# Wider slabs for the second half of the attention-gate modulation: two 512-column parts in place of four 256-column parts, with a separate bank for the final row-to-column step

A Trainium2 kernel in Tile, reviewed for correctness before it was run.

## The reference

~~~python
import jax, jax.numpy as jnp
from jax import lax
import numpy as np
D_MODEL = 2048
BATCH = 1
SEQ = 128
DEPTH = 1
DEC_BATCH = 1
DEC_SEQ = 256
PAST_LEN = 128
GRID_W = 64
MLSTM_WIDTH = D_MODEL // 2
N_HEADS = 8
HEAD_DIM = MLSTM_WIDTH // N_HEADS
POOL_WIDTH = D_MODEL - MLSTM_WIDTH
POOL_WINDOWS = (2, 4, 8, 16)
N_POOL_GROUPS = len(POOL_WINDOWS)
POOL_GROUP_DIM = POOL_WIDTH // N_POOL_GROUPS
N_GATES = 4
PROJ_WIDTH = 4 * MLSTM_WIDTH + N_GATES * N_HEADS + POOL_WIDTH
D_FF = 4 * D_MODEL
CHUNK = 128
N_MOD = 6
EPS = 1e-6
kernel_name = "hymba_mlstm_pool_flow_step"
def _rmsnorm(x, w):
    xf = x.astype(jnp.float32)
    xf = xf * lax.rsqrt(jnp.mean(xf * xf, axis=-1, keepdims=True) + EPS)
    return (xf * w.astype(jnp.float32)).astype(x.dtype)
def _adaln(cond, ada_w, ada_b):
    mod = jax.nn.silu(cond) @ ada_w + ada_b
    return mod.reshape(cond.shape[0], N_MOD, D_MODEL)
def _mlstm_scan(q, k, v, li, lf, C0, n0, m0):
    B, T, H, Dh = q.shape
    nc = T // CHUNK
    def to_chunks(a):
        a = a.reshape((B, nc, CHUNK, H) + a.shape[3:])
        return jnp.moveaxis(a, (1, 3), (0, 2))
    mask = jnp.tril(jnp.ones((CHUNK, CHUNK), dtype=bool))
    def step(carry, xs):
        C, n, m = carry
        qc, kc, vc, lic, lfc = xs
        b = jnp.cumsum(lfc, axis=-1)
        dmat = jnp.where(mask, b[..., :, None] - b[..., None, :] + lic[..., None, :], -jnp.inf)
        m_inter = b + m[..., None]
        m_t = jnp.maximum(m_inter, jnp.max(dmat, axis=-1))
        s = jnp.einsum('bhtd,bhsd->bhts', qc, kc) * jnp.exp(dmat - m_t[..., None])
        g = jnp.exp(m_inter - m_t)
        num = g[..., None] * jnp.einsum('bhtd,bhde->bhte', qc, C) + jnp.einsum('bhts,bhse->bhte', s, vc)
        den = g * jnp.einsum('bhtd,bhd->bht', qc, n) + jnp.sum(s, axis=-1)
        h = num / jnp.maximum(jnp.abs(den), jnp.exp(-m_t))[..., None]
        b_last = b[..., -1]
        decay = b_last[..., None] - b + lic
        m_new = jnp.maximum(b_last + m, jnp.max(decay, axis=-1))
        wk = kc * jnp.exp(decay - m_new[..., None])[..., None]
        g_state = jnp.exp(b_last + m - m_new)
        C_new = g_state[..., None, None] * C + jnp.einsum('bhsd,bhse->bhde', wk, vc)
        n_new = g_state[..., None] * n + jnp.sum(wk, axis=2)
        return (C_new, n_new, m_new), h
    (C, n, m), h = lax.scan(step, (C0, n0, m0),
                            (to_chunks(q), to_chunks(k), to_chunks(v), to_chunks(li), to_chunks(lf)))
    h = jnp.moveaxis(h, (0, 2), (1, 3)).reshape(B, T, H, Dh)
    return h, C, n, m
def _mlstm_bidir(q, k, v, gates, C0, n0, m0):
    li_f = gates[:, :, 0]
    lf_f = jax.nn.log_sigmoid(gates[:, :, 1])
    li_b = gates[:, :, 2]
    lf_b = jax.nn.log_sigmoid(gates[:, :, 3])
    rev = lambda a: jnp.flip(a, axis=1)
    h_f, Cf, nf, mf = _mlstm_scan(q, k, v, li_f, lf_f, C0[:, 0], n0[:, 0], m0[:, 0])
    h_b, Cb, nb, mb = _mlstm_scan(rev(q), rev(k), rev(v), rev(li_b), rev(lf_b), C0[:, 1], n0[:, 1], m0[:, 1])
    h = h_f + rev(h_b)
    return h, jnp.stack([Cf, Cb], axis=1), jnp.stack([nf, nb], axis=1), jnp.stack([mf, mb], axis=1)
def _centred_pool_minus_self(x, window):
    L = x.shape[-2]
    xf = x.astype(jnp.float32)
    cs = jnp.cumsum(xf, axis=-2)
    cs = jnp.concatenate([jnp.zeros_like(cs[..., :1, :]), cs], axis=-2)
    t = jnp.arange(L)
    lo = jnp.maximum(t - window // 2, 0)
    hi = jnp.minimum(t + window // 2, L)
    total = jnp.take(cs, hi, axis=-2) - jnp.take(cs, lo, axis=-2)
    mean = total / (hi - lo).astype(jnp.float32)[:, None]
    return (mean - xf).astype(x.dtype)
def _pool_mixer(u, pool_w, pool_scale, grid_w):
    B, L, _ = u.shape
    if grid_w is not None:
        rows = L // grid_w
        u = u.reshape(B, rows, grid_w, POOL_WIDTH)
    groups = [_centred_pool_minus_self(u[..., gi * POOL_GROUP_DIM:(gi + 1) * POOL_GROUP_DIM], w)
              for gi, w in enumerate(POOL_WINDOWS)]
    p = jnp.stack(groups, axis=-2)
    y = jnp.einsum('...gc,gcd->...gd', p, pool_w).reshape(B, L, POOL_WIDTH)
    return y * pool_scale
def _layer(x, mod, C0, n0, m0, w_in, gate_bias, mlstm_norm_w, pool_w, pool_scale, w_out, norm_w, w1, w2, grid_w):
    B, T, _ = x.shape
    shift_a, scale_a, gate_a, shift_f, scale_f, gate_f = [mod[:, i][:, None, :] for i in range(N_MOD)]
    h = _rmsnorm(x, norm_w[0]) * (1 + scale_a) + shift_a
    proj = h @ w_in
    M = MLSTM_WIDTH
    q, k, v, o, g, u = jnp.split(proj, [M, 2 * M, 3 * M, 4 * M, 4 * M + N_GATES * N_HEADS], axis=-1)
    f32 = jnp.float32
    q = q.reshape(B, T, N_HEADS, HEAD_DIM).astype(f32) * (HEAD_DIM ** -0.5)
    k = k.reshape(B, T, N_HEADS, HEAD_DIM).astype(f32)
    v = v.reshape(B, T, N_HEADS, HEAD_DIM).astype(f32)
    gates = g.reshape(B, T, N_GATES, N_HEADS).astype(f32) + gate_bias.astype(f32)
    hm, C, n, m = _mlstm_bidir(q, k, v, gates, C0.astype(f32), n0.astype(f32), m0.astype(f32))
    hm = _rmsnorm(hm, mlstm_norm_w.reshape(N_HEADS, HEAD_DIM)).astype(x.dtype)
    hm = hm.reshape(B, T, M) * jax.nn.sigmoid(o)
    hp = _pool_mixer(u, pool_w, pool_scale, grid_w)
    mix = jnp.concatenate([hm, hp], axis=-1) @ w_out
    x = x + gate_a * _rmsnorm(mix, norm_w[1])
    h = _rmsnorm(x, norm_w[2]) * (1 + scale_f) + shift_f
    y = jnp.square(jax.nn.relu(h @ w1)) @ w2
    x = x + gate_f * _rmsnorm(y, norm_w[3])
    return x, C, n, m
def setup_inputs(seed: int = 0) -> dict:
    key = jax.random.key(seed)
    ks = jax.random.split(key, 20)
    nrm = jax.random.normal
    f32 = jnp.float32
    x_prompt = nrm(ks[0], (BATCH, SEQ, D_MODEL), f32)
    x_sample = nrm(ks[1], (DEC_BATCH, DEC_SEQ, D_MODEL), f32)
    c = nrm(ks[2], (DEC_BATCH, D_MODEL), f32)
    state_C = 0.5 * nrm(ks[3], (DEC_BATCH, DEPTH, 2, N_HEADS, HEAD_DIM, HEAD_DIM), f32)
    state_n = 0.5 * nrm(ks[4], (DEC_BATCH, DEPTH, 2, N_HEADS, HEAD_DIM), f32)
    state_m = 0.5 * nrm(ks[5], (DEC_BATCH, DEPTH, 2, N_HEADS), f32)
    c_ctx = nrm(ks[6], (D_MODEL,), f32)
    w_in = nrm(ks[7], (DEPTH, D_MODEL, PROJ_WIDTH), f32) * D_MODEL ** -0.5
    ib = 0.1 * nrm(ks[8], (DEPTH, 2, N_HEADS), f32)
    fb = jnp.linspace(3.0, 6.0, N_HEADS, dtype=f32) + 0.1 * nrm(ks[9], (DEPTH, 2, N_HEADS), f32)
    gate_bias = jnp.stack([ib[:, 0], fb[:, 0], ib[:, 1], fb[:, 1]], axis=1)
    mlstm_norm_w = 1.0 + 0.1 * nrm(ks[10], (DEPTH, MLSTM_WIDTH), f32)
    pool_w = nrm(ks[11], (DEPTH, N_POOL_GROUPS, POOL_GROUP_DIM, POOL_GROUP_DIM), f32) * POOL_GROUP_DIM ** -0.5
    pool_scale = 1.0 + 0.1 * nrm(ks[12], (DEPTH, POOL_WIDTH), f32)
    w_out = nrm(ks[13], (DEPTH, MLSTM_WIDTH + POOL_WIDTH, D_MODEL), f32) * (MLSTM_WIDTH + POOL_WIDTH) ** -0.5
    ada_w = nrm(ks[14], (DEPTH, D_MODEL, N_MOD * D_MODEL), f32) * (0.5 * D_MODEL ** -0.5)
    ada_b = 0.02 * nrm(ks[15], (DEPTH, N_MOD * D_MODEL), f32)
    norm_w = 1.0 + 0.1 * nrm(ks[16], (DEPTH, 4, D_MODEL), f32)
    w1 = nrm(ks[17], (DEPTH, D_MODEL, D_FF), f32) * D_MODEL ** -0.5
    w2 = nrm(ks[18], (DEPTH, D_FF, D_MODEL), f32) * D_FF ** -0.5
    return {"x_prompt": x_prompt, "x_sample": x_sample, "c": c,
            "state_C": state_C, "state_n": state_n, "state_m": state_m,
            "c_ctx": c_ctx, "w_in": w_in, "gate_bias": gate_bias, "mlstm_norm_w": mlstm_norm_w,
            "pool_w": pool_w, "pool_scale": pool_scale, "w_out": w_out,
            "ada_w": ada_w, "ada_b": ada_b, "norm_w": norm_w, "w1": w1, "w2": w2}
def reference(x_prompt, x_sample, c, state_C, state_n, state_m, c_ctx, w_in, gate_bias, mlstm_norm_w,
              pool_w, pool_scale, w_out, ada_w, ada_b, norm_w, w1, w2):
    B = x_prompt.shape[0]
    yp = x_prompt
    ys = x_sample
    new_C, new_n, new_m = [], [], []
    for layer in range(DEPTH):
        params = (w_in[layer], gate_bias[layer], mlstm_norm_w[layer], pool_w[layer], pool_scale[layer],
                  w_out[layer], norm_w[layer], w1[layer], w2[layer])
        mod_ctx = _adaln(c_ctx[None, :], ada_w[layer], ada_b[layer])
        C0 = jnp.zeros((B, 2, N_HEADS, HEAD_DIM, HEAD_DIM), jnp.float32)
        n0 = jnp.zeros((B, 2, N_HEADS, HEAD_DIM), jnp.float32)
        m0 = jnp.zeros((B, 2, N_HEADS), jnp.float32)
        yp, Cc, nc_, mc = _layer(yp, mod_ctx, C0, n0, m0, *params, None)
        new_C.append(Cc)
        new_n.append(nc_)
        new_m.append(mc)
        mod_lat = _adaln(c, ada_w[layer], ada_b[layer])
        ys, _, _, _ = _layer(ys, mod_lat, state_C[:, layer], state_n[:, layer], state_m[:, layer], *params, GRID_W)
    new_state_C = jnp.stack(new_C, axis=1)
    new_state_n = jnp.stack(new_n, axis=1)
    new_state_m = jnp.stack(new_m, axis=1)
    return (yp, ys, new_state_C, new_state_n, new_state_m)
_drawn_inputs = setup_inputs
def setup_inputs(seed=0):
    import zlib
    import numpy as np
    out = dict(_drawn_inputs(seed))
    spreads = {}
    factors = {'state_C': 5.431, 'state_n': 8.0, 'state_m': 8.0, 'mlstm_norm_w': 3.875}
    for name, (base, spread) in spreads.items():
        noise = np.random.default_rng([zlib.crc32(name.encode()), seed]).standard_normal(out[name].shape)
        drawn = base * np.exp(spread * noise) if base else spread * noise
        out[name] = __import__('jax').numpy.asarray(drawn.astype(out[name].dtype))
    for name, factor in factors.items():
        out[name] = (out[name] * factor).astype(out[name].dtype)
    return out
~~~

## The kernel before

This version passed the check below.

Parts that the change does not touch are left out, as marked.

~~~python
from contextlib import ExitStack
import concourse.bass as bass
import concourse.tile as tile
from concourse import mybir
from concourse._compat import with_exitstack
F32 = mybir.dt.float32
F32R = mybir.dt.float32r
AF = mybir.ActivationFunctionType
ALU = mybir.AluOpType
AX = mybir.AxisListType
P = 128
D = 2048
KT = D // P
NTOK = 384
NH = 8
M = 1024
DFF = 8192
EPS = 1e-6
WINDOWS = (2, 4, 8, 16)
GROUPS = ((0, 128), (128, 384))
C_ID, C_ONE, C_SEL, C_U, C_NU, C_L, C_NL, C_PC, C_PL = 0, 1, 2, 3, 4, 5, 6, 7, 11
N_CST = 15
N_SLOT = 55
N_W = 4
N_ADA = 4
N_E = 1
XT_AT = 0
ADA_STEPS = (4, 0, 4, 0, 0)
X_ORDER = "tatatatattaatabata"
N_X = 4
RATE_GF = 0.4
RATE_GS = 0.25
S_FIRST, S_LAST, N_LAST = 1, 6, 2
LAG = 4
RATES = (1.5, 1.3, 1.3)
GATE_AT = 1, 6, 10
# ... lines 37 to 43 left out
):
    nc = tc.nc
    w_in, w_out, w1, w2, ada_w = w_in[0], w_out[0], w1[0], w2[0], ada_w[0]
    const = ctx.enter_context(tc.tile_pool(name="const", bufs=1))
    wp = ctx.enter_context(tc.tile_pool(name="wp", bufs=3))
    slots = ctx.enter_context(tc.tile_pool(name="slots", bufs=N_SLOT))
    ada_scope = ExitStack()
    adap = ada_scope.enter_context(tc.tile_pool(name="adap", bufs=1, side="right"))
    psum = ctx.enter_context(tc.tile_pool(name="psum", bufs=8, space=bass.MemoryType.PSUM))
    dram = ctx.enter_context(tc.tile_pool(name="dram", bufs=1, space=bass.MemoryType.DRAM))
    def slot(name, dt=F32):
        return slots.tile([P, 386], dt, tag="t", name=name)
    def bank(name):
        return psum.tile([P, 512], F32, tag="ps", name=name)
    cst = const.tile([P, 3, P], F32, name="cst")
    cs_src = consts.rearrange("p (n q) -> p n q", q=P)
    ident = cst[:, C_ID, :]
    ones = cst[:, C_ONE, :]
    cc = const.tile([P, 2, 16], F32, name="cc")
    vp_scope, pre_scope = ExitStack(), ExitStack()
    vp = vp_scope.enter_context(tc.tile_pool(name="vp", bufs=1))
    pre = pre_scope.enter_context(tc.tile_pool(name="pre", bufs=1))
    prm = pre.tile([P, 2, P], F32, name="prm")
    masks = vp.tile([P, N_CST - 3, P], F32, name="masks")
    nc.scalar.dma_start(cc[:, 0, :], c_ctx.rearrange("(p j) -> p j", j=16))
    nc.scalar.dma_start(cc[:, 1, :], c[0].rearrange("(p j) -> p j", j=16))
    nc.scalar.dma_start(cst[:, 0:3], cs_src[:, 0:3])
    vsb = [vp.tile([P, NH, 129], F32, name=f"v{i}") for i in range(3)]
    gsb = vp.tile([P, 3, 32], F32, name="gsb")
    x_tok = [pre.tile([P, D], F32, tag=f"x{i}", name=f"xtok{i}") for i in range(3)]
    for t, src in zip(x_tok, (x_prompt[0], x_sample[0, 0:128], x_sample[0, 128:256])):
        nc.sync.dma_start(t, src)
    nc.scalar.dma_start(prm[0:96, 1, :], ada_b[0].rearrange("(r p) -> r p", p=P))
    nc.scalar.dma_start(prm[0:64, 0, :], norm_w[0].rearrange("i (k p) -> (i k) p", p=P))
    nc.scalar.dma_start(prm[64:72, 0, :], mlstm_norm_w[0].rearrange("(k p) -> k p", p=P))
    nc.scalar.dma_start(prm[72:80, 0, :], pool_scale[0].rearrange("(k p) -> k p", p=P))
    gbias = const.tile([P, 32], F32, name="gbias")
    nc.gpsimd.dma_start(gbias, gate_bias[0].rearrange("g h -> (g h)").partition_broadcast(P))
    mprev = const.tile([40, 3], F32, name="mprev")
# ... lines 83 to 85 left out
    mhalf = const.tile([P, 8], F32, name="mhalf")
# ... lines 87 to 89 left out
    cT = adap.tile([P, 16, 38], F32, name="cT")
    nc.vector.memset(cT, 0.0)
    sg = const.tile([P, 2, 16], F32, name="sg")
    nc.scalar.activation(sg, cc, AF.Exp, scale=-1.0)
    nc.vector.tensor_scalar(sg, sg, 1.0, None, op0=ALU.add)
    nc.vector.reciprocal(sg, sg)
    nc.vector.tensor_tensor(sg, cc, sg, op=ALU.mult)
    nc.vector.tensor_copy(cT[:, :, 6:8], sg.rearrange("p g j -> p j g"))
    prmT = const.tile([P, 176], F32, name="prmT")
    nw = prmT[:, 0:64].rearrange("p (i k) -> p i k", k=KT)
# ... lines 100 to 102 left out
    def load_w(pieces, name, n=1024, after=(), later=None):
        raw = wp.tile([P, 1024], F32, tag="raw", name=f"raw_{name}", bufs=3)
        a = pieces[0][1].shape[1]
        rv = raw[:, 0:n].rearrange("p (a b) -> p a b", a=a)
        for off, src in pieces:
            load_w.ins = nc.sync.dma_start(rv[:, :, off:off + src.shape[2]], src).ins
        hi = wp.tile([P, 1024], F32R, tag="hi", name=f"hi_{name}", bufs=N_W)
        lo = wp.tile([P, 1024], F32R, tag="lo", name=f"lo_{name}", bufs=N_W)
        with ExitStack() as es:
            for ins in after:
                es.enter_context(tc.issue_after(ins))
            nc.scalar.activation(hi[:, 0:n], raw[:, 0:n], AF.Copy)
            low = lambda: nc.vector.tensor_tensor(lo[:, 0:n], raw[:, 0:n], hi[:, 0:n].bitcast(F32), op=ALU.subtract)
            if later is None:
                low()
# ... lines 118 to 138 left out
    def gemm_T(w, cols, xs, n, evac, feeds=(), korder=(0, 1, 2, 3), name="g", hold=None):
        wv = wview(w)
        acc = {}
        for g, c0 in enumerate(cols):
            for o in range(2):
                acc[g, o] = bank(f"acc_{name}_{c0}_{o}")
        beside = hold or (lambda ki, g: steps_done[-LAG] if len(steps_done) >= LAG else ())
        for ki, kc in enumerate(korder):
            for g, c0 in enumerate(cols):
                hi, lo = load_w([(0, wv[:, 4 * kc:4 * kc + 4, c0:c0 + 256])], f"{name}_{c0}_{kc}", after=beside(ki, g))
                for k in range(4):
                    xh, xl = xs(4 * kc + k)
                    for o in range(2):
                        mm3(acc[g, o][:, 0:n], hi[:, k, o * P:(o + 1) * P], lo[:, k, o * P:(o + 1) * P],
                            xh[:, 0:n], xl[:, 0:n], ki == 0 and k == 0, ki == 3 and k == 3)
                steps_done.append([])
                for f in feeds:
                    f()
        for g, c0 in enumerate(cols):
            for o in range(2):
                evac(c0 // P + o, acc[g, o])
    def split_T(src, name, n=NTOK):
        hi, lo = slot(f"{name}h", F32R), slot(f"{name}l", F32R)
        nc.scalar.activation(hi[:, 0:n], src, AF.Copy)
        nc.vector.tensor_tensor(lo[:, 0:n], src, hi[:, 0:n].bitcast(F32), op=ALU.subtract)
        return hi, lo
    def rstd_cols(out, ss, n, scale):
        nc.vector.tensor_scalar(out, ss, scale, EPS, op0=ALU.mult, op1=ALU.add)
        nc.gpsimd.tensor_tensor(out, out, mhalf[:, 0:n], op=ALU.pow)
    def bcast_row(col, name, ps=None):
        dg = slot(f"dg_{name}")
        dgv = dg[:, 0:NTOK].rearrange("p (i t) -> p i t", t=P)
        nc.vector.tensor_tensor(dgv, ident.unsqueeze(1).to_broadcast([P, 3, P]), col.unsqueeze(2).to_broadcast([P, 3, P]), op=ALU.mult)
        ps = bank(f"bc_{name}") if ps is None else ps
        nc.tensor.matmul(ps[:, 0:NTOK], ones, dg[:, 0:NTOK], start=True, stop=True)
        return ps
    mod = const.tile([P, 6, KT, 2], F32, name="mod")
    aw = ada_w.rearrange("(p j) n -> p j n", j=16)
    def ada_gate(parts, raws):
        n = len(parts)
        ps = bank("ada_gate")
        for b, (i, k0, _) in enumerate(parts):
            j0 = 0
            while j0 < 16:
                run = []
                for raw in raws:
                    m = min(raw.shape[1], 16 - j0)
                    if m > 0:
                        nc.sync.dma_start(raw[:, 0:m], aw[:, j0:j0 + m, i * D + k0 * P:i * D + k0 * P + 256])
                        run += [(j0 + a, raw[:, a, :]) for a in range(m)]
                        j0 += m
                yield
                for j, slab in run:
                    g = j % 4
                    nc.tensor.matmul(ps[32 * g:32 * g + 32, 0:256], cT[:, j, 6 - 2 * b:38 - 2 * b], slab,
                                     start=b == 0 and j < 4, stop=b == n - 1 and j >= 12)
                if b < n - 1 or j0 < 16:
                    yield
        yield from ada_rows(parts, ps)
    def ada_mat(parts, tags=("ada",), raws=None):
        n, nk = len(parts), parts[0][2]
        w, nj = nk * P, 8 // nk
        ps = bank(f"ada_{parts[0][0]}_{parts[0][1]}")
        for b, (i, k0, _) in enumerate(parts):
            c0 = i * D + k0 * P
            for j0 in range(0, 16, nj):
                tag = tags[b % len(tags)]
                raw = raws.pop(0) if raws else None
                if raw is None:
                    raw = (wp if tag == "lo" else adap).tile([P, nj, w], F32, tag=tag, name=f"ada_raw_{i}_{k0}_{j0}", bufs=N_W if tag == "lo" else N_ADA)
                    nc.sync.dma_start(raw, aw[:, j0:j0 + nj, c0:c0 + w])
                for a in range(nj):
                    j = j0 + a
                    g = j % 4
                    nc.tensor.matmul(ps[32 * g:32 * g + 32, 0:w], cT[:, j, 6 - 2 * b:38 - 2 * b], raw[:, a, :],
                                     start=b == 0 and j < 4, stop=b == n - 1 and j >= 12)
                if b < n - 1 or j0 + nj < 16:
                    yield
        yield from ada_rows(parts, ps)
    def ada_rows(parts, ps):
        n, nk = len(parts), parts[0][2]
        w = nk * P
        sb = adap.tile([P, 512], F32, tag="adasb", name=f"ada_sb_{parts[0][0]}_{parts[0][1]}", bufs=1)
        with tc.high_priority():
            nc.scalar.activation(sb[:, 0:w], ps[:, 0:w], AF.Copy)
        yield
        for k in range(nk):
            nc.tensor.matmul(ps[:, 256 + 8 * k:256 + 8 * k + 2 * n], sb[:, k * P:(k + 1) * P], cst[:, C_SEL, 0:2 * n], start=True, stop=True)
        for b, (i, k0, _) in enumerate(parts):
            ada_finish(i, k0, nk, ps[:, 256:256 + 8 * nk].rearrange("p (k r) -> p k r", r=8)[:, :, 2 * b:2 * b + 2])
        yield
    def ada_finish(i, k0, nk, ps):
        v = mod[:, i, k0:k0 + nk, :]
        nc.vector.tensor_tensor(
            v, ps,
            abias[:, i, k0:k0 + nk].unsqueeze(2).to_broadcast([P, nk, 2]), op=ALU.add)
        if i in (1, 4):
            w = nw[:, i // 2, k0:k0 + nk].unsqueeze(2).to_broadcast([P, nk, 2])
            nc.vector.scalar_tensor_tensor(v, v, 1.0, w, op0=ALU.add, op1=ALU.mult)
        elif i in (2, 5):
            w = nw[:, 1 if i == 2 else 3, k0:k0 + nk].unsqueeze(2).to_broadcast([P, nk, 2])
            nc.vector.tensor_tensor(v, v, w, op=ALU.mult)
    vec = {}
    def ada_vec(i, c, n):
        acc = vec["acc"].tile([P, 2, n], F32, tag="adaacc", name=f"ada_acc_{i}_{c}", bufs=1)
        c0, nj = i * D + c, vec["slab"] // n
        def load(t):
            raw = vec["pool"].tile([P, nj, n], F32, tag="ada", name=f"ada_raw_{i}_{c}_{t}", bufs=vec["bufs"])
            nc.sync.dma_start(raw, aw[:, nj * t:nj * t + nj, c0:c0 + n])
            return raw
        beside = vec.get("beside", {})
        raw = load(0)
        yield
        for t in range(16 // nj):
            if t in beside:
                next(beside[t], None)
            ahead = load(t + 1) if t < 16 // nj - 1 else None
            for a in range(nj):
                for g in range(2):
                    cj = sg[:, g, nj * t + a:nj * t + a + 1]
                    if t == 0 and a == 0:
                        nc.vector.tensor_scalar(acc[:, g, :], raw[:, a, :], cj, None, op0=ALU.mult)
                    else:
                        nc.vector.scalar_tensor_tensor(acc[:, g, :], raw[:, a, :], cj, acc[:, g, :], op0=ALU.mult, op1=ALU.add)
            raw = ahead
            if ahead is not None:
                yield
        yield
        w = n // 2
        nk = w // P
        if "end" in beside:
            next(beside["end"], None)
        ps = bank(f"adav_{i}_{c}")
        for h in range(2):
            for g in range(2):
                r = 32 * (2 * h + g)
                nc.tensor.matmul(ps[r:r + 32, 0:w], ones[:, 0:32], acc[:, g, h * w:(h + 1) * w], start=True, stop=True)
        sb = vec["pool"].tile([P, 512], F32, tag="adasb", name=f"adav_sb_{i}_{c}", bufs=1)
        nc.scalar.activation(sb[:, 0:w], ps[:, 0:w], AF.Copy)
        yield
        pf = bank(f"adaf_{i}_{c}")
        for k in range(nk):
            nc.tensor.matmul(pf[:, 4 * k:4 + 4 * k], sb[:, k * P:(k + 1) * P], ident[:, 0:P:32], start=True, stop=True)
        for h in range(2):
            ada_finish(i, c // P + nk * h, nk, pf[:, 0:4 * nk].rearrange("p (k r) -> p k r", r=4)[:, :, 2 * h:2 * h + 2])
        yield
    ksteps = [(k, 2) for k in range(0, KT, 2)]
    NS = len(ksteps)
    def first_ada():
        for k0, nk in ksteps:
            if k0 == 0:
                yield from ada_mat([(1, k0, nk)])
                yield from ada_mat([(0, k0, nk)], ("lo",))
            elif k0 == 2:
                yield from ada_mat([(0, k0, nk), (1, k0, nk)])
            else:
                yield from ada_eight(k0)
    def ada_eight(k0):
        ps = bank(f"ada_{k0}")
        raws = []
        for m in (3, 3, 2):
            for _ in range(m):
                i, j0 = divmod(4 * len(raws), 16)
                raw = (spare.pop(0) if len(raws) < 4 else
                       adap.tile([P, 4, 256], F32, tag="ada", name=f"ada_raw_{i}_{k0}_{j0}", bufs=N_ADA))
                if len(raws) < 4:
                    spare.append(raw)
                nc.sync.dma_start(raw, aw[:, j0:j0 + 4, i * D + k0 * P:i * D + k0 * P + 256])
                raws.append(raw)
            if m == 3:
                yield
        for b, i in enumerate((0, 1)):
            for j in range(16):
                g = j % 4
                nc.tensor.matmul(ps[32 * g:32 * g + 32, 0:256], cT[:, j, 6 - 2 * b:38 - 2 * b], raws[4 * i + j // 4][:, j % 4, :],
                                 start=b == 0 and j < 4, stop=b == 1 and j >= 12)
        yield from ada_rows([(0, k0, 2), (1, k0, 2)], ps)
    ada0 = first_ada()
    pp = bank("pp")
    nc.tensor.transpose(pp[:, 0:96], prm[0:96, 1, :], ident[0:96, 0:96])
    nc.tensor.transpose(pp[:, 96:176], prm[0:80, 0, :], ident[0:80, 0:80])
    nc.vector.tensor_copy(prmT[:, 80:176], pp[:, 0:96])
    nc.vector.tensor_copy(prmT[:, 0:80], pp[:, 96:176])
    ssq = const.tile([P, 3, 2], F32, name="ssq")
    junk = wp.tile([P, 1024], F32, tag="hi", name="junk", bufs=N_W)
    rx = const.tile([P, 3], F32, name="rx")
# ... lines 325 to 327 left out
    xT_dram = dram.tile([P, KT, NTOK], F32, name="xT_dram")
    xT = []
    rbc = pre.tile([P, NTOK], F32, name="rbc")
    ss = const.tile([P, 3], F32, name="ss")
    nc.vector.tensor_reduce(ss, ssq, axis=AX.X, op=ALU.add)
    rstd_cols(rx, ss, 3, 1.0 / D)
    def transpose_x(k):
        ps = bank(f"xt_{k}")
        for i in range(3):
            nc.tensor.transpose(ps[:, i * P:(i + 1) * P], x_tok[i][:, k * P:(k + 1) * P], ident)
# ... lines 338 to 353 left out
    u_sb = [pre.tile([P, D], F32, tag=f"x{i}", name=f"u{i}") for i in range(3)]
    spare = [t.rearrange("p (j c) -> p j c", c=256) for t in (*(t[:, M:] for t in u_sb), masks[:, 0:8].rearrange("p n q -> p (n q)"))]
    for i in range(3):
        nc.gpsimd.memset(vsb[i][:, :, 128:129], 1.0)
# ... lines 358 to 391 left out
    for s in range(NS):
        for ci, (kind, c0, w) in enumerate(chunks):
            k0, nk = ksteps[s]
            hi, lo, n = w_first if s == 0 and ci < 2 else load_chunk(s, ci, h_ins if s == 0 else ())
            if s == NS - 1 and ci == 4:
                with tc.issue_after(load_w.ins):
                    nc.sync.dma_start(masks, cs_src[:, 3:N_CST])
            acc = [bank(f"{kind}_{c0}_{s}_{i}") for i in range(3)]
            ways = ((0, 0), (1, 0), (0, 1))
            for ps in [ways[n:n + 1] for n in range(3)] if s == ci == 0 else [ways]:
                for k in range(nk):
                    for i in range(3):
                        for a, b in ps:
                            nc.tensor.matmul(acc[i][:, 0:n], h[k0 + k][a][:, i * P:(i + 1) * P], (hi, lo)[b][:, k, :],
                                             start=k == 0 and a + b == 0, stop=k == nk - 1 and b == 1)
                    if ci == 3 and k == 0:
                        next(ada0, None)
# ... lines 409 to 431 left out
    def pooling():
        for gi in range(4):
            ph = []
            for ct in range(2):
                ps = bank(f"pool_{gi}_{ct}")
                for i in range(3):
                    c0 = gi * 256 + ct * P
                    nc.tensor.matmul(ps[:, i * P:(i + 1) * P], u_sb[i][:, c0:c0 + P], masks[:, (C_PC if i == 0 else C_PL) + gi - 3, :], start=True, stop=True)
                ph.append(split_T(ps[:, 0:NTOK], f"p{gi}{ct}"))
            hi, lo = load_w([(0, pool_w[0, gi].rearrange("(k p) n -> p k n", p=P))], f"pw{gi}", n=512)
            yield
            for dt_ in range(2):
                ps = bank(f"poolo_{gi}_{dt_}")
                for ct in range(2):
                    s = slice(dt_ * P, (dt_ + 1) * P)
# ... lines 447 to 454 left out
    acol = vp.tile([P, 3, 2, 8], F32, name="acol")
    ecol = vp.tile([P, 3, 8, 2], F32, name="ecol")
    gcol = vp.tile([P, 3, 2, 8], F32, name="gcol")
    glast = vp.tile([P, 40], F32, name="glast")
    nT = vp.tile([P, 16], F32, name="nT")
    mrow = vp.tile([104, 3, P], F32R, name="mrow")
    pick = vp.tile([104, 40], F32R, name="pick")
    def gates():
        lf = vp.tile([P, 3, 2, 8], F32, name="lf")
        lt = vp.tile([P, 3, 2, 8], F32, name="lt")
        n_in = vp.tile([16, P], F32, name="n_in")
# ... lines 466 to 479 left out
        yield
        ps_a, ps_b = bank("ps_a"), bank("ps_b")
        tri = ((C_U, C_NU), (C_L, C_NL))
        for i in range(3):
            cols = slice(i * P, (i + 1) * P)
            for part in range(3):
                for d in range(2):
                    r = slice(32 * d, 32 * d + 8)
                    if part == 0:
                        nc.tensor.matmul(ps_a[r, cols], gv[:, i, d, 0, :], ident, start=True, stop=False)
                    elif part == 1:
                        nc.tensor.matmul(ps_a[r, cols], lf[:, i, d, :], masks[:, tri[d][1] - 3, :], start=False, stop=True)
                    else:
                        nc.tensor.matmul(ps_b[r, cols], lf[:, i, d, :], masks[:, tri[d][0] - 3, :], start=True, stop=True)
        for d in range(2):
            r = slice(32 * d, 32 * d + 8)
            nc.vector.tensor_copy(aS[r], ps_a[r, 0:NTOK].rearrange("p (i t) -> p i t", t=P))
            nc.scalar.activation(bS[r], ps_b[r, 0:NTOK].rearrange("p (i t) -> p i t", t=P), AF.Copy)
        mnew = vp.tile([40, 1], F32, name="mnew")
# ... lines 499 to 517 left out
        gd = vp.tile([40, 40], F32, name="gd")
# ... lines 519 to 522 left out
        for src, dst in ((aS, acol), (bS, ecol), (gS, gcol)):
            ps = bank("ps_col")
            i0 = 1 if dst is gcol else 0
            for i in range(i0, 3):
                nc.tensor.transpose(ps[:, i * 40:(i + 1) * 40], src[0:40, i, :], ident[0:40, 0:40])
            pv = ps[:, 0:120].rearrange("p (i r) -> p i r", r=40)
            for d in range(2):
                out = dst[:, :, :, d] if dst is ecol else dst[:, i0:, d, :]
                nc.vector.tensor_copy(out, pv[:, i0:, 32 * d:32 * d + 8])
        ps = bank("ps_n0")
        nc.tensor.transpose(ps[:, 0:16], n_in, ident[0:16, 0:16])
        nc.tensor.matmul(ps[:, 16:56], ones[0:40, :], gd, start=True, stop=True)
        nc.vector.tensor_copy(nT, ps[:, 0:16])
        nc.vector.tensor_copy(glast, ps[:, 16:56])
        yield
    q_sb, k_sb = [None] * NH, [None] * NH
    QS = 128.0 ** -0.5
    nout = vp.tile([P, 2, 8], F32, name="nout")
    ssh = vp.tile([P, 3, 8], F32, name="ssh")
    rsh = vp.tile([P, 3, 8], F32, name="rsh")
# ... lines 543 to 550 left out
    def attention(hp):
        h0 = 2 * hp
        C0, C1, hss = {}, {}, {}
        e = att.tile([P, 2, 2, 3, P], F32, tag="e", name=f"e_{hp}", bufs=N_E)
        for d in range(2):
            t = att.tile([P, 2, 129], F32, tag="C", name=f"C0_{hp}_{d}", bufs=5)
# ... lines 557 to 559 left out
        ws4 = att.tile([P, 4, 2], F32, tag="ws", name=f"ws_{hp}")
        steps = ((0, 0), (0, 1), (1, 0), (2, 1))
        def decays(d, hl):
            ps = bank(f"mb_{hp}_{d}_{hl}")
            c = 32 * d + h0 + hl
            nc.tensor.matmul(ps[:, 0:NTOK].rearrange("p (i t) -> p i t", t=P), pick[:, c:c + 1].to_broadcast([104, P]), mrow, start=True, stop=True)
            for i in range(3):
                nc.scalar.activation(e[:, d, hl, i, :], ps[:, i * P:(i + 1) * P], AF.Exp, bias=acol[:, i, d, h0 + hl:h0 + hl + 1])
# ... lines 568 to 577 left out
        def scores(i, sp):
            for hl in range(2):
                nc.tensor.matmul(sp[:, hl * P:(hl + 1) * P], k_sb[h0 + hl][:, i * P:(i + 1) * P], q_sb[h0 + hl][:, i * P:(i + 1) * P], start=True, stop=True)
        def keys(i, sp):
            for hl in range(2):
# ... lines 583 to 586 left out
        def weighted(i, d, sp):
            ws = ws4[:, steps.index((i, d))]
            wk = att.tile([P, 2, P], F32, tag="wk", name=f"wk_{hp}_{i}_{d}", bufs=4)
# ... lines 590 to 592 left out
        def update(i, d, wk):
            out = att.tile([P, 2, 129], F32, tag="C", name=f"C1_{hp}_{i}_{d}", bufs=5)
            ps = bank(f"cu_{hp}_{i}_{d}")
            pv = ps[:, 0:258].rearrange("p (h e) -> p h e", e=129)
            for hl in range(2):
                nc.tensor.matmul(pv[:, hl, :], wk[:, hl, :], vsb[i][:, h0 + hl, :], start=True, stop=True)
            if i == 0:
                steps_done[-1].append(nc.scalar.activation(out, pv, AF.Copy).ins)
# ... lines 601 to 604 left out
        def outputs(i):
            hs = att.tile([P, 2, P], F32, tag="hs", name=f"hs_{hp}_{i}", bufs=3)
            for hl in range(2):
                hd = h0 + hl
                ps = bank(f"num_{hp}_{i}_{hl}")
                num = ps[:, 0:260].rearrange("p (d e) -> p d e", e=130)[:, :, 0:129]
                for d in range(2):
                    nc.tensor.matmul(num[:, d], e[:, d, hl, i, :], vsb[i][:, hd, :], start=True, stop=True)
                if i > 0:
                    pi = bank(f"inter_{hp}_{i}_{hl}")
                    iv = pi[:, 0:260].rearrange("p (d e) -> p d e", e=130)[:, :, 0:129]
                    intra, num = num, att.tile([P, 2, 129], F32, tag="num", name=f"nsb_{hp}_{i}_{hl}", bufs=2)
                    for d in range(2):
                        cs = C0[d] if tokc[d][1] == i else C1[d]
                        nc.tensor.matmul(iv[:, d], q_sb[hd][:, i * P:(i + 1) * P], cs[:, hl, :], start=True, stop=True)
                    for d in range(2):
                        nc.scalar.activation(num[:, d], iv[:, d], AF.Copy, scale=gcol[:, i, d, hd:hd + 1])
                    nc.vector.tensor_tensor(num, num, intra, op=ALU.add)
                unread = (num if i > 0 else att.tile([P, 2, 129], F32, tag="num", name=f"sq_{hp}_{hl}", bufs=2))[:, 1, 0:128]
                dn = att.tile([P, 2], F32, tag="dn", name=f"dn_{hp}_{i}_{hl}", bufs=4)
# ... lines 625 to 632 left out
            hss[i] = hs
        s01, k01 = bank(f"s01_{hp}"), bank(f"k01_{hp}")
        scores(0, s01[:, 0:256])
        scores(1, s01[:, 256:512])
# ... lines 637 to 642 left out
        yield
        sk2 = bank(f"sk2_{hp}")
        scores(2, sk2[:, 0:256])
        keys(2, sk2[:, 256:512])
# ... lines 647 to 656 left out
        yield
        for i in (1, 2):
            outputs(i)
            yield
        yield
        yield
        for hl in range(2):
            hd = h0 + hl
            ps = bank(f"hT_{hp}_{hl}")
            for i in range(3):
                nc.tensor.transpose(ps[:, i * P:(i + 1) * P], hss[i][:, hl, :], ident)
            mix[hd] = slot(f"hnT{hd}")
            steps_done[-1].append(nc.scalar.activation(mix[hd][:, 0:NTOK], ps[:, 0:NTOK], AF.Copy, scale=mw[:, hd:hd + 1]).ins)
        yield
    def mid_vec():
        for i, q in ((4, 0), (4, 1), (3, 0), (3, 1), (2, 0)):
            yield from ada_vec(i, 1024 * q, 1024)
    ada2 = Feed(mid_vec(), RATES[0])
    def qk(g, feeds):
        gemm_T(w_in, [g * 256], hx, NTOK, evac_q, feeds, name="q")
        gemm_T(w_in, [M + g * 256], hx, NTOK, evac_k, feeds, name="k")
    def store_xT():
        for k in range(KT):
            with tc.issue_after(load_w.ins):
                nc.sync.dma_start(xT_dram[:, k, :], xT[k][:, 0:NTOK])
            yield
    fxt = Feed(store_xT(), 3.0)
    fp_, fg_ = Feed(pooling(), 1.0), Feed(gates(), 1.0)
    qk(0, (fxt, fg_, fp_))
    fxt.finish()
    fg_.finish()
    fp_.finish()
    pre_scope.close()
    att_scope = ExitStack()
    acc_scope = ExitStack()
    accp = acc_scope.enter_context(tc.tile_pool(name="accp", bufs=1, side="right", reuse_waits="tile"))
    vec.update(pool=adap, acc=accp, slab=1024, bufs=N_ADA)
    att = att_scope.enter_context(tc.tile_pool(name="att", bufs=2, reuse_waits="tile"))
    gslab = att.tile([P, 3, 256], F32, name="gslab", bufs=1)
    mat = ada_gate([(2, 8 + 2 * b, 2) for b in range(4)], (masks.rearrange("p n q -> p (n q)").rearrange("p (j c) -> p j c", c=256), gslab))
    vec.update(beside={GATE_AT[0]: mat, GATE_AT[1]: mat, GATE_AT[2]: mat, "end": mat})
    fa = []
    for g in range(1, 4):
        fa.append(Feed(attention(g - 1), 1.0))
        qk(g, (*fa[-2:], ada2))
    ada2.rate = RATES[1]
    mixs = [None] * KT
    def evac_o(t, ps):
        hd = t - 24
        s = slot(f"sig{hd}")[:, 0:NTOK]
        nc.scalar.activation(s, ps[:, 0:NTOK], AF.Sigmoid)
        nc.vector.tensor_tensor(mix[hd][:, 0:NTOK], mix[hd][:, 0:NTOK], s, op=ALU.mult)
    def split_pool():
        for k in range(8, 16):
            mixs[k] = split_T(mix[k][:, 0:NTOK], f"mx{k}")
            mix[k] = None
            yield
    fa.append(Feed(attention(3), 1.0))
    fs = Feed(split_pool(), 1.0)
    for g in range(4):
        gemm_T(w_in, [3 * M + g * 256], hx, NTOK, evac_o, (*fa[2:], *((fs,) if g >= 2 else ()), ada2), name="o")
    fs.finish()
    ps = bank("ps_nout")
    nc.tensor.transpose(ps[0:16, 0:P], nout.rearrange("p d h -> p (d h)"), ident)
    n_o = vp.tile([16, P], F32, name="n_o")
    nc.vector.tensor_copy(n_o, ps[0:16, 0:P])
    nc.gpsimd.dma_start(new_n[0, 0].rearrange("d h e -> (d h) e"), n_o)
    for f in fa:
        f.finish()
    att_scope.close()
    vp_scope.close()
    mlp = ctx.enter_context(tc.tile_pool(name="mlp", bufs=2, reuse_waits="tile"))
    y = [mlp.tile([P, D], F32, name=f"y{i}", bufs=1) for i in range(3)]
    xb_scope = ExitStack()
    xbp = xb_scope.enter_context(tc.tile_pool(name="xbp", bufs=1, side="right", reuse_waits="tile"))
    for k in range(8):
        mixs[k] = split_T(mix[k][:, 0:NTOK], f"mx{k}")
    ada2.rate = RATES[2]
# ... lines 735 to 756 left out
    for cols in ([0, 256], [512], [768], [1024], [1280], [1536], [1792]):
        if cols[0] in (768, 1024, 1280):
            for m in range(2):
                n = len(early)
                t = y[n // 2][:, 1024 * (n % 2):1024 * (n % 2) + 1024].rearrange("p (j c) -> p j c", c=256)
                nc.sync.dma_start(t, aw[:, 4 * (n % 4):4 * (n % 4) + 4, 5 * D + 256 * (n // 4):5 * D + 256 * (n // 4) + 256])
                early.append(t)
        gemm_T(w_out, cols, lambda k: mixs[k], NTOK, evac_mo, (ada2,), korder=(2, 3, 0, 1), name="wo")
    ada2.finish()
    for _ in mat:
        pass
    vec.pop("beside")
    def token_rstd_rows(accs, name, between=None):
        ps = bank(f"tr_{name}")
        na = len(accs)
        for n, acc in enumerate(accs):
            for i in range(3):
                token_rstd_rows.ins = nc.tensor.matmul(
                    ps[:, 496 + 3 * n + i:497 + 3 * n + i], acc[:, i * P:(i + 1) * P], ones[:, 0:1], start=True, stop=True).ins
        r = const.tile([P, 3], F32, name=f"r_{name}")
        if na == 1:
# ... lines 778 to 784 left out
    gf_dram = dram.tile([32, P], F32, name="gf_dram")
    def norm_h2():
        for k, (hi, lo) in enumerate(h2):
            t = mlp.tile([P, NTOK], F32, tag="z", name=f"h2n{k}", bufs=4)
# ... lines 789 to 796 left out
    def evac_pair(t, ps):
        z = relu_first(t, ps) if t < 10 else mlp.tile([P, NTOK], F32, tag="z", name=f"z{t}", bufs=4)
# ... lines 799 to 804 left out
        z0, s = z_even.pop(), mlp.tile([P, NTOK], F32, tag="z", name=f"s{t}", bufs=4)
# ... lines 806 to 811 left out
        else:
            s3, d = mlp.tile([P, NTOK], F32, tag="z", name=f"d{t}", bufs=4), slot(f"hd{t}", F32R)
# ... lines 814 to 822 left out
    def gate_f():
        yield from ada_mat([(5, 0, 2), (5, 2, 2)], raws=early)
        for q in (1, 2, 3):
            yield from ada_vec(5, 512 * q, 512)
            if q == 1:
                vec["half"] = True
                while vec["half"]:
                    yield
        ps = bank("gfT")
        t = slot("gfT")[0:32, 0:P]
        nc.tensor.transpose(ps[0:32, 0:P], mod[:, 5].rearrange("p k g -> p (k g)"), ident)
# ... lines 834 to 850 left out
    x1_dram = dram.tile([3, 4, 32, D], F32, name="x1_dram")
    x1_blk = x1_dram.rearrange("i q t c -> t (i q) c")
    def make_h2(k):
        if k < KT - N_X:
            hi, lo = slot(f"h2h{k}", F32R), slot(f"h2l{k}", F32R)
        else:
            hi, lo = (mlp.tile([P, 386], F32R, name=f"h2{c}{k}", bufs=1) for c in "hl")
# ... lines 858 to 880 left out
    def store_x1():
        for k in range(KT):
            t = xbp.tile([P, NTOK], F32, tag="x1b", name=f"x1b{k}", bufs=2)
# ... lines 884 to 890 left out
    r2bc = const.tile([P, NTOK], F32, name="r2bc")
    def relu_first(t, ps):
        z = mlp.tile([P, NTOK], F32, tag="z", name=f"z{t}", bufs=4)
        bz = mlp.tile([P, 2], F32, tag="bz", name=f"bz{t}")
# ... lines 895 to 909 left out
    def mlp_out(ch, feeds=(), done=None, n0=0):
        for n in range(n0, 4):
            ws = []
            acc = [bank(f"y_{ch}_{n}_{i}") for i in range(3)] if done is None or n < 3 else None
            for k0 in range(8 * ch, 8 * ch + 8, 2):
                w = load_w([(0, w2v[:, k0:k0 + 2, n * 512:(n + 1) * 512])], f"w2_{k0}_{n}")
# ... lines 916 to 951 left out
    def gate_late():
        while True:
            with tc.issue_after(late[0]):
                if next(gfg, "end") == "end":
# ... lines 956 to 974 left out
    ssy = mlp.tile([P, 3, 5], F32, name="ssy", bufs=1)
    ry = mlp.tile([P, 3], F32, name="ry", bufs=1)
    def done(i, a, b, side=iter(())):
        jk = vec["pool"].tile([P, 512], F32, tag="adasb", name=f"jky{i}_{a}")
# ... lines 979 to 989 left out
    def residual(i):
        dst = y_prompt[0] if i == 0 else y_sample[0, (i - 1) * P:i * P]
        for n, (a, b) in enumerate(pieces):
            nc.vector.scalar_tensor_tensor(y[i][:, a:b], y[i][:, a:b], ry[:, i:i + 1], x1t[i, a][:, 0:b - a], op0=ALU.mult, op1=ALU.add)
            (nc.sync if n % 2 else nc.scalar).dma_start(dst[:, a:b], y[i][:, a:b])
            yield
    def last_part(ws):
        side = iter(())
        for i, a, b in ((0, 0, 512), (1, 0, 512), (2, 0, 256), (2, 256, 512)):
            acc = bank(f"y_7_3_{i}_{a}")
            for k in range(8):
                w = ws[k // 2]
# ... lines 1002 to 1018 left out
    def mlp_seven(ch, n, strp, r16, r7, feeds=()):
        k0, c0, first = 8 * ch, 512 * n, ch == S_FIRST
        raws = {}
        for m, (r, c) in enumerate(((0, 0), (1, 0), (1, 1), (0, 1))):
            pool, tag = ((wp, "raw"), (strp, "raw2"))[m % 2]
            raws[r, c] = pool.tile([P, 1024], F32, tag=tag, name=f"w2_{ch}_{n}_{r}{c}", bufs=3 - m % 2)
            nc.sync.dma_start(raws[r, c].rearrange("p (j q) -> p j q", q=256),
                              w2v[:, k0 + r:k0 + 8:2, c0 + 256 * c:c0 + 256 * c + 256])
        b11, b21, b22, b12 = raws.values()
        banks = {m: bank(f"y_{ch}_{n}_{m}") for m in ("x7", "yz", "16", "23", "45")}
        def split(raw, name):
            hi = wp.tile([P, 1024], F32R, tag="hi", name=f"hi_{ch}_{n}_{name}", bufs=N_W)
            lo = wp.tile([P, 1024], F32R, tag="lo", name=f"lo_{ch}_{n}_{name}", bufs=N_W)
            nc.scalar.activation(hi, raw, AF.Copy)
            nc.vector.tensor_tensor(lo, raw, hi.bitcast(F32), op=ALU.subtract)
            return hi, lo
        def product(m, half, row, tok, w, start=True, stop=True, js=range(4)):
            acc = banks[m][:, 256 * half:256 * half + 256]
            for j in js:
# ... lines 1038 to 1102 left out
    for ch in range(8):
# ... lines 1104 to 1109 left out
        elif ch <= S_LAST:
            if ch == S_FIRST:
# ... lines 1112 to 1117 left out
                strp = str_scope.enter_context(tc.tile_pool(name="strp", bufs=1, side="right", reuse_waits="tile"))
                vec.update(pool=strp, acc=strp, slab=512, bufs=3, half=False)
                ff.rate = RATE_GS
                r16, r7 = strp.tile([P, 4, 512], F32, name="r16"), strp.tile([P, 4, 256], F32, name="r7")
# ... lines 1122 to 1169 left out
_INS = ['x_prompt', 'x_sample', 'c', 'state_C', 'state_n', 'state_m', 'c_ctx', 'w_in', 'gate_bias', 'mlstm_norm_w',
        'pool_w', 'pool_scale', 'w_out', 'ada_w', 'ada_b', 'norm_w', 'w1', 'w2', 'consts']
_OUTS = [((1, 128, 2048), 'float32'), ((1, 256, 2048), 'float32'), ((1, 1, 2, 8, 128, 128), 'float32'),
         ((1, 1, 2, 8, 128), 'float32'), ((1, 1, 2, 8), 'float32')]
def kernel(**inputs):
# ... lines 1175 to 1182 left out
    for name in _INS:
        a = _np.ascontiguousarray(inputs[name])
        arrays[f"in_{name}_dram"] = a
        args.append(nc.dram_tensor(f"in_{name}_dram", a.shape, _mybir.dt.from_np(a.dtype), kind="ExternalInput").ap())
    for i, (shape, dtype) in enumerate(_OUTS):
        dt = _mybir.dt.from_np(_np.dtype(dtype))
        args.append(nc.dram_tensor(f"out_{i}_dram", shape, dt, kind="ExternalOutput").ap())
# ... lines 1190 to 1194 left out
~~~

## The change

The upper half of the `gate_a` modulation (index 2, blocks 8 to 15) is computed beside the `ada_vec` work in whichever slab space is free. The change makes it two parts of 512 columns instead of four of 256, so each DMA row is 2 KiB and each matmul fills a whole PSUM bank. `masks` is viewed as three 512-wide slabs and `gslab` shrinks to one, which keeps eight load rounds in all. Since the accumulator now fills its bank, `ada_rows` takes a fresh bank for the selection matmuls when the width exceeds 256.

~~~diff
--- before.py
+++ after.py
@@ -183,15 +183,15 @@
                 run = []
                 for raw in raws:
                     m = min(raw.shape[1], 16 - j0)
                     if m > 0:
-                        nc.sync.dma_start(raw[:, 0:m], aw[:, j0:j0 + m, i * D + k0 * P:i * D + k0 * P + 256])
+                        nc.sync.dma_start(raw[:, 0:m], aw[:, j0:j0 + m, i * D + k0 * P:i * D + k0 * P + 512])
                         run += [(j0 + a, raw[:, a, :]) for a in range(m)]
                         j0 += m
                 yield
                 for j, slab in run:
                     g = j % 4
-                    nc.tensor.matmul(ps[32 * g:32 * g + 32, 0:256], cT[:, j, 6 - 2 * b:38 - 2 * b], slab,
+                    nc.tensor.matmul(ps[32 * g:32 * g + 32], cT[:, j, 6 - 2 * b:38 - 2 * b], slab,
                                      start=b == 0 and j < 4, stop=b == n - 1 and j >= 12)
                 if b < n - 1 or j0 < 16:
                     yield
         yield from ada_rows(parts, ps)
@@ -221,12 +221,14 @@
         sb = adap.tile([P, 512], F32, tag="adasb", name=f"ada_sb_{parts[0][0]}_{parts[0][1]}", bufs=1)
         with tc.high_priority():
             nc.scalar.activation(sb[:, 0:w], ps[:, 0:w], AF.Copy)
         yield
+        at = 256 if w <= 256 else 0
+        ps = ps if at else bank(f"adac_{parts[0][0]}_{parts[0][1]}")
         for k in range(nk):
-            nc.tensor.matmul(ps[:, 256 + 8 * k:256 + 8 * k + 2 * n], sb[:, k * P:(k + 1) * P], cst[:, C_SEL, 0:2 * n], start=True, stop=True)
+            nc.tensor.matmul(ps[:, at + 8 * k:at + 8 * k + 2 * n], sb[:, k * P:(k + 1) * P], cst[:, C_SEL, 0:2 * n], start=True, stop=True)
         for b, (i, k0, _) in enumerate(parts):
-            ada_finish(i, k0, nk, ps[:, 256:256 + 8 * nk].rearrange("p (k r) -> p k r", r=8)[:, :, 2 * b:2 * b + 2])
+            ada_finish(i, k0, nk, ps[:, at:at + 8 * nk].rearrange("p (k r) -> p k r", r=8)[:, :, 2 * b:2 * b + 2])
         yield
     def ada_finish(i, k0, nk, ps):
         v = mod[:, i, k0:k0 + nk, :]
         nc.vector.tensor_tensor(
@@ -691,10 +693,10 @@
     acc_scope = ExitStack()
     accp = acc_scope.enter_context(tc.tile_pool(name="accp", bufs=1, side="right", reuse_waits="tile"))
     vec.update(pool=adap, acc=accp, slab=1024, bufs=N_ADA)
     att = att_scope.enter_context(tc.tile_pool(name="att", bufs=2, reuse_waits="tile"))
-    gslab = att.tile([P, 3, 256], F32, name="gslab", bufs=1)
-    mat = ada_gate([(2, 8 + 2 * b, 2) for b in range(4)], (masks.rearrange("p n q -> p (n q)").rearrange("p (j c) -> p j c", c=256), gslab))
+    gslab = att.tile([P, 1, 512], F32, name="gslab", bufs=1)
+    mat = ada_gate([(2, 8, 4), (2, 12, 4)], (masks.rearrange("p n q -> p (n q)").rearrange("p (j c) -> p j c", c=512), gslab))
     vec.update(beside={GATE_AT[0]: mat, GATE_AT[1]: mat, GATE_AT[2]: mat, "end": mat})
     fa = []
     for g in range(1, 4):
         fa.append(Feed(attention(g - 1), 1.0))
~~~

## The check

The check is the build for the chip, then a run in the instruction-level simulator with its race detector on. The run must end, and the outputs must be finite and agree with the reference within bounds. The ways it can end:

A. it passes
B. a data race: two accesses to the same memory (SBUF, PSUM or DRAM) that nothing orders, a PSUM bank conflict among them
C. a semaphore race: a wait that different increments can meet, or an increment or clear that is not ordered with a wait and can change what the wait sees
D. deadlock or hang: instructions wait on each other for ever, whether the build finds the cycle, the simulator stops, or the run times out
E. NaN or inf turns up in an output or on the way
F. wrong values: finite, but they differ from the reference by more than the check allows
G. a read of memory that was never written or still holds another tile's data, or an access out of bounds
H. the build refuses the kernel: no space, an operand or instruction that the hardware rules do not allow, or a check of the builder such as low-precision accumulation
I. the chip stops the program with an error

## The review, before the run

**Shapes and indices (safe).** `masks` holds 12·128 = 1536 floats per partition, which is 3 slabs of 512. `gslab` adds one, so a round covers 4 values of `j`. Each part takes 4 rounds and there are 8 rounds in total, as before (9 + 7 values, 2 rounds, 4 parts). The columns are 4096+1024..1536 and 4096+1536..2048, which is blocks 8–11 and 12–15. `gslab` drops from 768 to 512 floats, so SBUF space does not grow.

**Accumulation (safe).** The first round carries `j` = 0..3, one per quadrant, and each opens its own quadrant with `start`. The two parts land on rows 2b and 2b+1 of each quadrant through `cT[:, j, 6 - 2 * b:38 - 2 * b]`, and the other columns of that window are zero. The output is 512 fp32 columns, exactly one bank, which the Trainium skill page on PSUM gives as the limit. `ada_vec` already issues fp32 matmuls of 512 columns.

**Selection step (values safe).** With `at = 0`, `nk = 4` and `n = 2`, the writes are `8k:8k+4`. The read is `0:32` viewed as (4, 8), columns `2b:2b+2`. Nothing unwritten is read. Callers with `nk = 2` keep `at = 256` and the old path.

**Slab reuse (safe).** Each round's DMA into `masks` and `gslab` follows the previous round's matmuls, and Tile orders the two. The rounds fall on the same generator steps as before, so the slab lifetimes relative to the scope closes do not change.

**Slot order (least trusted).** `mat` is advanced from inside `ada_vec` at t = 1, 6, 10 and at `"end"`, four times per call. Its steps are: odd steps 1–15 load, and even steps 2–14 multiply. Step 16 does the last multiplies, falls into `ada_rows` and writes `sb`. Step 17 runs the selection matmuls. Calls 13–16 belong to the fourth `ada_vec`, (3, 1). Step 16 is therefore its `"end"` call, and step 17 is at t = 1 of the fifth, (2, 0).

In code order this gives:
1. Step 16 writes the gate's `sb`, tag `adasb`, `bufs=1`.
2. The fourth `ada_vec` writes its own `sb`. It has the same tag and, with `vec["pool"]` set to `adap`, the same pool and single slot.
3. The fourth `ada_vec` writes `pf = bank("adaf_3_1024")` from that second `sb`.
4. Step 17 reads the gate's `sb` and writes `bank("adac_2_8")`.

The second `sb` cannot take its slot until the matmuls of item 4 have read the first. In the old version those matmuls wrote `ps[:, 256 + 8 * k:...]`, part of a bank that already had its slot. They could therefore be scheduled ahead of items 2 and 3, and the inversion was harmless.

Now item 4 is the first write of a new tile of tag `ps`. First writes within a tag keep code order, so `adac_2_8` must come after `adaf_3_1024`. That closes a cycle:
- `adac` waits for the first write of `adaf`.
- `adaf` needs the second `sb`.
- The second `sb` needs the `adasb` slot.
- That slot is freed only by the matmuls that write `adac`.

Eight free banks would not help, because the block is the order within the tag and the single `adasb` slot. Feed rates do not help either, because the interleaving is fixed inside `ada_vec`. `tc.high_priority()` covers only the first copy.

The remaining doubt is whether the omitted lines repoint `vec["pool"]` before the fourth call. `gate_f` later still allocates from `adap` through `ada_rows`, and the shown switch to `strp` comes only at `S_FIRST`. The single shared slot therefore very likely stands.

**Races and numerics.** Tile generates the ordering, and the sums have the same terms in the same `j` order per quadrant. Nothing new appears there.

Chances: A 0.13, B 0.01, C 0.01, D 0.79, E 0.005, F 0.02, G 0.015, H 0.015, I 0.005.

Forecast: D

## The result

The version deadlocked.

~~~text
DeadlockException: Deadlock detected!
Tile adav_sb_3_1024_5576 (needed by I-5577, InstActivation from kernel.py::279) is waiting for a slot of tag 'adasb' of pool 'adap' (bufs=1); all of that tag's slots are held by ada_sb_2_8_5569.
Tile hi_wo_1280_2_5827 (needed by I-5829, InstActivation from kernel.py::114) is waiting for a slot of tag 'hi' of pool 'wp' (bufs=4); all of that tag's slots are held by hi_wo_1024_0_5745, hi_wo_1024_1_5779, hi_wo_1024_2_5664, hi_wo_1024_3_5698.
Tile raw_wo_1280_1_5931 (needed by I-5932, InstDMACopy from kernel.py::108) is waiting for a slot of tag 'raw' of pool 'wp' (bufs=3); all of that tag's slots are held by raw_wo_1280_0_5897, raw_wo_1280_2_5825, raw_wo_1280_3_5863.
Tile ada_raw_5_512_2_7535 (needed by I-7536, InstDMACopy from kernel.py::249) is waiting for a slot of tag 'ada' of pool 'adap' (bufs=4); all of that tag's slots are held by ada_raw_5_2_12_6358, ada_raw_5_2_8_6352, ada_raw_5_512_0_7316, ada_raw_5_512_1_7418.
If the tiles on a line above must be live at the same time, raise bufs= for their tag or give some of them another tag.
  line 1192, in kernel: with _tile.TileContext(nc) as tc:
~~~

## The repair

A later version passed the same check. Against the failing version:

~~~diff
--- before.py
+++ after.py
@@ -217,19 +217,18 @@
         yield from ada_rows(parts, ps)
     def ada_rows(parts, ps):
         n, nk = len(parts), parts[0][2]
         w = nk * P
         sb = adap.tile([P, 512], F32, tag="adasb", name=f"ada_sb_{parts[0][0]}_{parts[0][1]}", bufs=1)
         with tc.high_priority():
             nc.scalar.activation(sb[:, 0:w], ps[:, 0:w], AF.Copy)
         yield
         at = 256 if w <= 256 else 0
-        ps = ps if at else bank(f"adac_{parts[0][0]}_{parts[0][1]}")
         for k in range(nk):
             nc.tensor.matmul(ps[:, at + 8 * k:at + 8 * k + 2 * n], sb[:, k * P:(k + 1) * P], cst[:, C_SEL, 0:2 * n], start=True, stop=True)
         for b, (i, k0, _) in enumerate(parts):
             ada_finish(i, k0, nk, ps[:, at:at + 8 * nk].rearrange("p (k r) -> p k r", r=8)[:, :, 2 * b:2 * b + 2])
         yield
     def ada_finish(i, k0, nk, ps):
         v = mod[:, i, k0:k0 + nk, :]
         nc.vector.tensor_tensor(
             v, ps,
~~~

## Why

The fault is the new line `ps = ps if at else bank(f"adac_{parts[0][0]}_{parts[0][1]}")` in `ada_rows`. It meets the single `adasb` slot that the gate shares with `ada_vec`.

**Position of the gate's steps.** `ada_gate` has two parts of four rounds. Odd steps 1 to 15 load, and even steps 2 to 14 multiply. Step 16 does the last multiplies and fills `sb`, and step 17 runs the selection matmuls. `ada_vec` advances it four times per call, at t = 1, 6, 10 and at `"end"`. Step 16 is therefore the `"end"` of the fourth call, (3, 1). Step 17 falls at t = 1 of the fifth call, (2, 0).

**Code order.**
1. Step 16 writes `ada_sb_2_8`, tag `adasb`, `bufs=1`. This is the holder.
2. The fourth `ada_vec` writes `adav_sb_3_1024`, the same tag and pool. This is the waiter, and it comes later in code.
3. The fourth `ada_vec` writes `bank("adaf_3_1024")` from that tile.
4. Step 17 reads `ada_sb_2_8` and writes `bank("adac_2_8")`.

**The cycle.** The waiter needs the slot of the holder. The holder lets go only after the matmuls of item 4. Those matmuls are the first write of a tile of tag `ps`. First writes within a tag keep code order, so they must follow the first write of `adaf_3_1024`. That write reads the waiter. The tool's first line gives the slot half of this cycle, with the same two tiles.

In the passing version the same inversion over `adasb` existed. There item 4 wrote columns 256 and up of the gate bank, which already had its slot, so it could be scheduled ahead of items 2 and 3.

**The repair.** One line is deleted, the one that takes `adac`. The selection matmuls now write inside columns 0 to 31 of the gate's own bank, four columns in each eight. They are no longer a first write, so the ordering half of the cycle is gone. This cures the cause and does not merely silence the check. The bank's full width has already been copied to `sb` by the `AF.Copy`, and the matmuls read `sb`, so overwriting the bank loses nothing. The Trainium skill's page on PSUM says a starting matmul clears written-bits, not data, so earlier selection columns survive the later ones.

The line with `at` stays and is not the cure. Columns 256 to 287 would also fit, since the whole bank is already in `sb` (not run). The wider slabs, the 512-column matmuls and the smaller `gslab` also stay in the repaired version, so they do not cause the fault by themselves; the width matters only because `w` above 256 sent the gate to the fresh bank.

**Not settled.** The tool names no wait on tag `ps`; that half rests on the first-write rule and on the one-line repair. The other three lines of the message name waiters that come later in code than their holders, in the `w_out` products and the index 5 modulation. They fit work stuck behind the blocked `ps` order, but no run isolates them. Whether a second `adasb` slot would also have built was not run.

## On a chip

The scheduler refuses the kernel at build time, so no program exists that could harm a chip. No data dependence forbids running the selection matmuls before the second `adasb` write, and the earlier passing version relies on that freedom; the cycle lies in the builder's ordering and slots. This rests on the tool message and the code.

## The review in hindsight

The review was right, and it predicted the very pair of tiles. The deciding step was to count the generator's 17 steps against the four calls per `ada_vec`. That placed step 16 before the fourth `ada_vec`'s own `sb` and step 17 after its `adaf` bank. It then asked whether the reads that free the slot could still be moved forward: "Now item 4 is the first write of a new tile of tag `ps`." That explains both why the earlier version passed with the same single slot and why this one could not.

Its remaining doubt, whether `vec["pool"]` was repointed before the fourth call, is closed by the message: the waiting `adav_sb_3_1024` belongs to pool `adap`.

One thing was left unsaid. The review accepted the fresh bank as part of the design and did not note that it was needless, since `nc.scalar.activation(sb[:, 0:w], ps[:, 0:w], AF.Copy)` has emptied the bank before the selection matmuls run. This did not affect the forecast, but it is the whole of the repair.

## What to carry to other kernels

When a change gives an existing step a new tile, check what else must be first-written before it in that tag, and not only how many slots are free. A step that used to write an already placed tile could be moved forward; a first write cannot pass earlier first writes of its tag. For interleaved generators that share a one-slot tag, write out the code order of each fill, the reads that free it, and the new tiles those reads write. Before adding a bank, see whether the old one has already been copied out and can be written again.
